# A change to a kernel

A Trainium2 kernel in Tile. Each change is traced through the code before it is run; then its result is given, and at the end why.

## The inputs

From the reference program:

~~~python
D_MODEL = 1024
BATCH = 1
SEQ = 1024
DEPTH = 1
D_ATTN = D_MODEL // 2
HEAD_DIM_A = 64
N_HEADS_A = D_ATTN // HEAD_DIM_A
DILATED_BRANCHES = ((128, 1), (512, 4), (2048, 16))
BAND_BLOCK = 128
D_MLSTM = D_MODEL // 2
N_HEADS_M = 4
HEAD_DIM_M = D_MLSTM // N_HEADS_M
CONV_WIDTH = 4
MLSTM_CHUNK = 128
D_MIX = D_ATTN + D_MLSTM
PROJ_WIDTHS = (D_ATTN, D_ATTN, D_ATTN, D_MLSTM, D_MLSTM, D_MLSTM, N_HEADS_M, N_HEADS_M)
N_EXPERTS = 32
TOP_K = 4
D_EXPERT = D_MODEL
SWIGLU_LIMIT = 7.0
SWIGLU_ALPHA = 1.702
MOE_BLOCK = 128
DEEPNORM_ALPHA = (2 * DEPTH) ** 0.25
DEEPNORM_BETA = (8 * DEPTH) ** -0.25
LN_EPS = 1e-5
RMS_EPS = 1e-6
kernel_name = "hymba_dilated_mlstm_moe_deepnorm"
~~~

The reference program's inputs, by name, type and shape:

~~~text
x: float32 [1, 1024, 1024]
w_in: float32 [1, 1024, 3080]
conv_w: float32 [1, 4, 512]
conv_b: float32 [1, 512]
w_mq: float32 [1, 4, 128, 128]
w_mk: float32 [1, 4, 128, 128]
b_igate: float32 [1, 4]
b_fgate: float32 [1, 4]
mnorm_g: float32 [1, 512]
w_out: float32 [1, 1024, 1024]
ln1_g: float32 [1, 1024]
ln1_b: float32 [1, 1024]
w_router: float32 [1, 1024, 32]
b_router: float32 [1, 32]
w_gate: float32 [1, 32, 1024, 1024]
b_gate: float32 [1, 32, 1024]
w_up: float32 [1, 32, 1024, 1024]
b_up: float32 [1, 32, 1024]
w_down: float32 [1, 32, 1024, 1024]
b_down: float32 [1, 32, 1024]
ln2_g: float32 [1, 1024]
ln2_b: float32 [1, 1024]
~~~

## The kernel

This version passes the check below. Parts that the changes do not touch are left out, as marked.

~~~python
from contextlib import ExitStack
import numpy as np
import concourse.bass as bass
import concourse.tile as tile
from concourse import mybir
from concourse.bass import ds
F32 = mybir.dt.float32
F32R = mybir.dt.float32r
BF = mybir.dt.bfloat16
I32 = mybir.dt.int32
U32 = mybir.dt.uint32
AF = mybir.ActivationFunctionType
OP = mybir.AluOpType
AX = mybir.AxisListType
PSUM = bass.MemoryType.PSUM
DRAM = bass.MemoryType.DRAM
SP = mybir.EngineType.SP
POOL = mybir.EngineType.Pool
S = 1024
D = 1024
NT = S // 128
E = 32
TOPK = 4
ALPHA = 2.0 ** 0.25
# ... lines 25 to 30 stand in the diff
CAP = [sum(128 // FOLDS[u] for u in b) for b in BLOCKS]
XC = 1
# ... lines 33 to 38 stand in the diff
def make_consts():
    p = np.arange(128)[:, None]
    cols = {}
    cols["ident"] = (p == np.arange(128)[None]).astype(np.float32)
    cols["iota_m0"] = np.broadcast_to(1 + np.arange(128)[None], (128, 128))
    cols["iota_m1"] = np.broadcast_to(129 + np.arange(128)[None], (128, 128))
    cols["iota_f"] = np.broadcast_to(129 + np.arange(128)[None] % 32, (128, 128))
    cols["iota_w"] = np.broadcast_to(129 + np.arange(128)[None] % 64, (128, 128))
    cols["upper"] = (p < np.arange(128)[None]).astype(np.float32)
    cols["maskT"] = np.where(p <= np.arange(128)[None], 0.0, NEG)
    cols["iota_e"] = np.broadcast_to(np.arange(E)[None], (128, E))
    cols["revkey"] = np.broadcast_to(E - 1 - np.arange(E)[None], (128, E))
    cols["revcol"] = E - 1 - p % E
    blk = np.arange(128)[None]
    cols["iota_blk"] = np.where(blk // E == p // E, blk % E, -1)
    cols["pcol"] = p
    cols["dum_m"] = 1024 + p
    cols["dum_f"] = 1024 + p % 32
    cols["dum_w"] = 1024 + p % 64
    cols["mul_m"] = np.ones((128, 1))
    cols["mul_f"] = np.full((128, 1), 4)
    cols["mul_w"] = np.full((128, 1), 2)
    cols["add_m"] = np.zeros((128, 1))
    cols["add_f"] = p // 32
    cols["add_w"] = p // 64
    cols["e_col"] = p % E
# ... lines 65 to 70 stand in the diff
        v = np.asarray(v, np.float32)
        CONST_COLS[k] = (off, v.shape[1])
        off += v.shape[1]
        parts.append(v)
    q = np.arange(128)[:, None]
    c = np.arange(1024)[None]
    d = q + 128 * (7 - c // 128) - c % 128
    cnt = ((d >= 0) & (d <= 128)).astype(int) + ((d >= 0) & (d <= 512) & (d % 4 == 0)) + ((d >= 0) & (d % 16 == 0))
    amask = np.where(cnt > 0, np.log(np.maximum(cnt, 1)), NEG).astype(np.float32)
    rows = np.zeros((4, 2, S), np.float32)
    rows[:, 0] = (np.arange(S) % 128 != 0)
    rows[:, 1] = np.where(np.arange(S) % 128 == 0, NEG, 0.0)
    return np.ascontiguousarray(np.concatenate(parts, 1)), amask, rows
CONSTS, AMASK, GROWS = make_consts()
class Build:
    def __init__(self, nc, tc, I, out):
        self.nc, self.tc, self.I, self.out = nc, tc, I, out
    def split(self, hi, lo, src):
        self.nc.scalar.copy(hi, src)
        self.lastv = self.nc.vector.tensor_tensor(lo, src, hi.bitcast(F32), op=OP.subtract)
    def after(self, later, earlier, kind=mybir.DependencyClass.NoSync):
        self.tc.add_manual_dep(later.ins, earlier.ins.name,
                               mybir.DependencyInfo(kind, mybir.DependencyReason.DATA), reason="order")
    def log_exp_tables(self, last):
        load = self.nc.scalar.preload_act_table_set("natural_log_exp_and_others")
        self.after(load, last)
        return load
    def run(self):
        nc, tc, I = self.nc, self.tc, self.I
        self.dram = tc.alloc_tile_pool(name="dram", bufs=1, space=DRAM)
        self.cp = tc.alloc_tile_pool(name="const", bufs=1)
        cst = self.cp.tile([128, CONSTS.shape[1]], F32, name="cst")
        self.cst = cst
        self.C = {k: cst[:, o:o + n] for k, (o, n) in CONST_COLS.items()}
# ... lines 105 to 107 left out
    def mixer(self):
        nc, tc, I, C = self.nc, self.tc, self.I, self.C
        dram = self.dram
        hs = self.hs = dram.tile([1152, D], F32, name="hs")
        acc = self.acc = dram.tile([1152, D], F32, name="acc")
# ... lines 113 to 118 left out
        mixd = dram.tile([S, D], F32, name="mixd")
# ... lines 120 to 122 left out
        bsp = self.bsp = dram.tile([E, 3, 2, D], BF, name="bsp")
        bsf = self.bsf = dram.tile([E, 4, 3, 2, 256], BF, name="bsf")
        ident = C["ident"]
# ... lines 126 to 129 left out
        self.pq = tc.alloc_tile_pool(name="pq1", bufs=1, side="right")
        n_raw, n_ch = 3, 4
        def chunk(shape, name):
            n = int(np.prod(shape[1:]))
            pad = [128] + shape[1:-1] + [1040 * shape[-1] // n]
            raw = self.pq.tile(shape, F32, name="wraw", bufs=n_raw, padded_shape=pad)
            hi = self.pq.tile(shape, F32R, name="whi", bufs=n_ch, padded_shape=pad)
            lo = self.pq.tile(shape, F32R, name="wlo", bufs=n_ch, padded_shape=pad)
            return raw, hi, lo
        def ev_tok(dst):
            def f(t, accs):
                e = self.pq.tile([128, 512], F32, name="ev", tag="ev", bufs=4)
# ... lines 142 to 145 left out
        ch = None
        for k in range(8):
            if k % 2 == 0:
                ch = chunk([128, 2, 512], "v")
            raw, hi, lo = ch
            xr = self.pq.tile([128, S], F32, name="wraw", bufs=3, padded_shape=[128, 1040])
            nc.sync.dma_start(raw[:, k % 2], I["w_in"][k * 128:(k + 1) * 128, 1024:1536])
            for hs_ in ([slice(0, 512), slice(512, S)] if k == 0 else [slice(0, S)]):
                nc.sync.dma_start(xr[:, hs_], I["xT"][k * 128:(k + 1) * 128, hs_])
            if k == 1:
                nc.sync.dma_start(self.cst, I["consts"])
            self.split(hi[:, k % 2], lo[:, k % 2], raw[:, k % 2])
            self.split(xh[:, k, 0:512], xl[:, k, 0:512], xr[:, 0:512])
            self.split(xh[:, k, 512:], xl[:, k, 512:], xr[:, 512:])
            for t in range(NT):
                ts_ = slice(t * 128, (t + 1) * 128)
                for i, (a, b) in enumerate(((xh, hi), (xh, lo), (xl, hi))):
# ... lines 163 to 167 left out
        ps = tc.alloc_tile_pool(name="mps", bufs=1, space=PSUM, reuse_waits="tile")
        n_acc = 4
        def load_group(c0, width):
            hi, lo = [], []
            for j in range(4):
                raw, h, l = chunk([128, 2, width], "w")
                nc.sync.dma_start(raw, I["w_in"][j * 256:(j + 1) * 256, c0:c0 + width].rearrange(
                    "(k p) f -> p k f", p=128))
                self.split(h, l, raw)
                hi.append(h)
                lo.append(l)
            return hi, lo
        def s_group(c0, width, evict):
            hi, lo = load_group(c0, width)
            half = width if width <= 512 else width // 2
            nh = width // half
            for t in range(NT):
                accs = [ps.tile([128, half], F32, name="acc", bufs=n_acc, padded_shape=[128, 512])
                        for _ in range(nh)]
                ts_ = slice(t * 128, (t + 1) * 128)
                for k in range(8):
                    wh, wl = hi[k // 2][:, k % 2, :], lo[k // 2][:, k % 2, :]
                    for i, (a, b) in enumerate(((xh, wh), (xh, wl), (xl, wh))):
                        for n in range(nh):
                            nc.tensor.matmul(accs[n], a[:, k, ts_], b[:, n * half:(n + 1) * half],
                                             start=(k == 0 and i == 0), stop=(k == 7 and i == 2))
                evict(t, accs)
        def w_tile(w_at, n, evict):
            a_ = ps.tile([128, 512], F32, name="acc", bufs=n_acc)
            ns = slice(n * 512, (n + 1) * 512)
            for k in range(8):
                wh, wl = w_at(k)
                for i, (w, x) in enumerate(((wh, xh), (wh, xl), (wl, xh))):
                    nc.tensor.matmul(a_, w, x[:, k, ns], start=(k == 0 and i == 0), stop=(k == 7 and i == 2))
            evict(a_)
        def w_group(c0, evict):
            hi, lo = load_group(c0, 512)
            for f in range(4):
                fs = slice(f * 128, (f + 1) * 128)
                for n in range(2):
                    w_tile(lambda k: (hi[k // 2][:, k % 2, fs], lo[k // 2][:, k % 2, fs]), n,
                           lambda a_: evict(f, n, a_))
        pg = tc.alloc_tile_pool(name="pg", bufs=1)
        mg = pg.tile([128, 512], F32, name="mg")
        nc.sync.dma_start(mg, I["mnorm_g"].to_broadcast([128, 512]))
        bg = pg.tile([128, 8], F32, name="bg")
        nc.sync.dma_start(bg, I["b_if"].to_broadcast([128, 8]))
        gtok = pg.tile([128, NT, 8], F32, name="gtok")
        def ev_om(t, accs):
            so = pg.tile([128, 512], F32, name="so", bufs=2)
            nc.scalar.activation(so[:, :260], accs[0], AF.Sigmoid)
            nc.scalar.activation(so[:, 260:], accs[1][:, :252], AF.Sigmoid)
# ... lines 220 to 224 left out
        nc.sync.dma_start(cw, I["conv_wT"].rearrange("(f p) j -> p f j", p=128))
        cb = pg.tile([128, 4, 1], F32, name="cb")
        nc.sync.dma_start(cb, I["conv_b"].rearrange("(f p) j -> p f j", p=128))
        xms = {}
        def ev_xm(f, n, a_):
# ... lines 230 to 234 left out
            if n == 1:
                y = pg.tile([128, S], F32, name="cy", bufs=2)
                nc.vector.tensor_scalar(y, xm[:, 0:S], cw[:, f, 0:1], None, op0=OP.mult)
                for j in range(1, 4):
                    nc.vector.scalar_tensor_tensor(y, xm[:, j:j + S], cw[:, f, j:j + 1], y,
                                                   op0=OP.mult, op1=OP.add)
                s_ = pg.tile([128, S], F32, name="cs", bufs=1)
                sig = nc.scalar.activation(s_, y, AF.Sigmoid, bias=cb[:, f, :])
                if f == 3:
                    self.tables = self.log_exp_tables(sig)
                nc.vector.scalar_tensor_tensor(y, y, cb[:, f, :], s_, op0=OP.add, op1=OP.mult)
                nc.sync.dma_start(xcT[f * 128:(f + 1) * 128, :], y)
# ... lines 247 to 252 stand in the diff
            if j < 2:
                nc.vector.tensor_tensor(bt, bt, b3[:, j], op=OP.subtract)
        for j in range(3):
            nc.sync.dma_start(bsp[:, j], b3[:, j])
            for g in range(4):
                nc.sync.dma_start(bsf[:, g, j], b3[:, j, g * 256:(g + 1) * 256])
        gr = pg.tile([4, 2, S], F32, name="gr")
        nc.sync.dma_start(gr, I["grows"])
        ip = pg.tile([4, S], F32, name="ip")
        fp = pg.tile([4, S], F32, name="fp")
        for g, dst in ((0, ip), (1, fp)):
# ... lines 264 to 272 left out
        self.after(nc.scalar.activation(ga, ga, AF.Exp, scale=-1.0), self.tables)
# ... lines 274 to 278 left out
        mm = pg.tile([4, 1 + NT], F32, name="mm")
        nc.vector.memset(mm[:, 0:1], 0.0)
        nc.vector.tensor_tensor_scan(mm[:, 1:], fp[:, 127::128], gb[:, 127::128], 0.0,
                                     op0=OP.max, op1=OP.add)
        r3 = lambda t_: t_.rearrange("h (c l) -> h c l", c=NT)
        mprev = mm[:, 0:NT, None].to_broadcast([4, NT, 128])
        nc.vector.tensor_tensor(r3(fp), r3(fp), mprev, op=OP.max)
# ... lines 286 to 288 left out
        nc.vector.tensor_tensor(r3(ga), r3(fp), mprev, op=OP.subtract)
        nc.scalar.activation(ga, ga, AF.Exp, scale=-1.0)
# ... lines 291 to 295 left out
        nc.scalar.activation(st[64:68], gb, AF.Exp, scale=-1.0)
        nc.vector.tensor_tensor(r3(ip), r3(ip), r3(fp)[:, :, 127:128].to_broadcast([4, NT, 128]),
# ... lines 298 to 311 left out
        def qk_proj(j):
            hi, lo = [], []
            for g in range(2):
                raw, h, l = chunk([128, 4, 2, 128], "qk")
                for w in range(2):
                    nc.sync.dma_start(raw[:, :, w], I["w_in"][g * 512:(g + 1) * 512,
                                                            w * 512 + j * 128:w * 512 + (j + 1) * 128].rearrange(
                        "(k p) f -> p k f", p=128))
                self.split(h, l, raw)
                hi.append(h)
                lo.append(l)
            for w, dst, scale in ((0, qd, 0.125), (1, kd, 1.0)):
                for n in range(2):
                    ns = slice(n * 512, (n + 1) * 512)
                    def evict(a_):
                        h_ = self.pq.tile([128, 512], F32R, name="qh", tag="ev", bufs=4)
                        l_ = self.pq.tile([128, 512], F32R, name="ql", tag="ev", bufs=4)
                        nc.scalar.activation(h_, a_, AF.Copy, scale=scale)
                        nc.vector.scalar_tensor_tensor(l_, a_, scale, h_.bitcast(F32), op0=OP.mult, op1=OP.subtract)
# ... lines 331 to 333 left out
                    w_tile(lambda k: (hi[k // 4][:, k % 4, w], lo[k // 4][:, k % 4, w]), n, evict)
        po = tc.alloc_tile_pool(name="po", bufs=1, reuse_waits="tile")
        am = po.tile([128, S], F32, name="am")
        nc.sync.dma_start(am, I["amask"])
# ... lines 338 to 352 left out
        self.pq = tc.alloc_tile_pool(name="pq2", bufs=1, side="right", reuse_waits="tile")
        n_raw, n_ch = 2, 2
        ps.release()
        ps = tc.alloc_tile_pool(name="aps", bufs=1, space=PSUM, reuse_waits="tile")
# ... lines 357 to 360 left out
        nc.sync.dma_start(wq, I["w_mq"].rearrange("h e f -> e h f"))
        nc.sync.dma_start(wk, I["w_mk"].rearrange("h e f -> e h f"))
        Ct = pm.tile([128, 4, 129], F32, name="Ct")
        maskT = C["maskT"][:, None, :].to_broadcast([128, 4, 128])
        def mlstm(c):
            cs = slice(c * 128, (c + 1) * 128)
# ... lines 367 to 380 left out
            nc.scalar.activation(qT, qp, AF.Copy, scale=128 ** -0.5)
# ... lines 382 to 419 left out
            for h in range(4):
                nc.scalar.activation(sq, num[:, h, 0:128], AF.Square, scale=sm[:, 1, h:h + 1],
# ... lines 422 to 441 left out
        def scores(o, g):
            P = {}
            rl = pt_.tile([128, 4, 2], F32, name="rl", bufs=3)
            for i in range(4 * g, 4 * g + 4):
                nk = (i + 1) * 128
                off = S - nk
                for h in range(2):
# ... lines 449 to 451 left out
                    for n, a in enumerate(range(0, nk, 512)):
# ... lines 453 to 465 left out
        def values(j, o, g, P, rl):
            oT = ps.tile([128, 512], F32, name="pv", bufs=1)
            nk = 4 * g + 4
            for k in range(nk):
# ... lines 470 to 472 left out
                for h in range(2):
# ... lines 474 to 481 left out
                    pT.append(t)
                for h in range(2):
                    nc.tensor.matmul(oT[64 * h:64 * h + 64, (4 - n) * 128:], o["v"][:, k, 64 * h:64 * h + 64],
                                     pT[h][:, :n].rearrange("p a b -> p (a b)"), start=k == 0, stop=k == nk - 1,
                                     skip_group_check=True)
# ... lines 487 to 512 left out
        pw = tc.alloc_tile_pool(name="pw", bufs=1, side="right", reuse_waits="tile")
        woh = pw.tile([128, 8, D], F32R, name="woh")
        wol = pw.tile([128, 8, D], F32R, name="wol")
        for k in range(8):
            raw = pw.tile([128, D], F32, name="woraw", bufs=2)
            nc.sync.dma_start(raw, I["w_out"][k * 128:(k + 1) * 128, :])
            self.split(woh[:, k, :], wol[:, k, :], raw)
        px = tc.alloc_tile_pool(name="px", bufs=1, side="right", reuse_waits="tile")
# ... lines 521 to 524 left out
        self.pk = tc.alloc_tile_pool(name="pk", bufs=1, reuse_waits="tile")
        self.ph = tc.alloc_tile_pool(name="ph", bufs=1, reuse_waits="tile")
        pc = tc.alloc_tile_pool(name="pc", bufs=1, reuse_waits="tile")
        tiles = []
        def load_tile(t):
            ts_ = slice(t * 128, (t + 1) * 128)
            mx = px.tile([128, D], F32, name="mixt", bufs=2)
            nc.sync.dma_start(mx, mixd[ts_, :])
            xt = px.tile([128, D], F32, name="xt", bufs=2)
            nc.sync.dma_start(xt, I["x"][ts_, :])
            tiles.append((mx, xt))
        load_tile(0)
        wr = pc.tile([128, 8, E], F32, name="wr")
        nc.sync.dma_start(wr, I["w_router"].rearrange("(k p) e -> p k e", p=128))
        br = pc.tile([128, E], F32, name="br")
        nc.sync.dma_start(br, I["b_router"].to_broadcast([128, E]))
        g1 = pc.tile([128, D], F32, name="g1")
        b1 = pc.tile([128, D], F32, name="b1")
        nc.sync.dma_start(g1, I["ln1_g"].to_broadcast([128, D]))
        nc.sync.dma_start(b1, I["ln1_b"].to_broadcast([128, D]))
        bdr = pc.tile([128, D], F32, name="bdr")
        nc.gpsimd.memset(bdr[0:32], 0.0)
        for j in range(1, 4):
            nc.sync.dma_start(bdr[32 * j:32 * j + 32], I["b_down"])
        bdh = self.bdh = self.ph.tile([128, D], F32R, name="bdh")
        bdl = self.bdl = self.ph.tile([128, D], F32R, name="bdl")
        self.split(bdh, bdl, bdr)
        self.route_init()
        zr = pc.tile([128, D], F32, name="zr")
# ... lines 554 to 557 left out
        def mixed(t):
            if t:
                load_tile(t)
            mh = px.tile([128, 8, 128], F32R, name="mh", bufs=2)
            ml = px2.tile([128, 8, 128], F32R, name="ml", bufs=2)
            for g in range(2):
# ... lines 564 to 566 left out
                self.split(mh[:, 4 * g:4 * g + 4], ml[:, 4 * g:4 * g + 4], tp)
            mT[t] = mh, ml
        def project(t, n):
            if n == 0:
                zs[t] = px2.tile([128, D], F32, name="z", bufs=2)
            mh, ml = mT[t]
            ns = slice(n * 512, (n + 1) * 512)
            a_ = ps.tile([128, 512], F32, name=("acc", "s")[n], bufs=(n_acc, N_S)[n])
            for k in range(8):
                for i, (a, b) in enumerate(((mh, woh), (mh, wol), (ml, woh))):
# ... lines 577 to 579 left out
        def norm(t):
# ... lines 581 to 583 left out
            halves = [slice(g * 512, (g + 1) * 512) for g in range(2)]
            for g, ns in enumerate(halves):
# ... lines 586 to 592 left out
            self.rsqrt(mv[:, 2:3], mv[:, 1:2], pc, [128, 1], between=centred)
            hh = self.ph.tile([128, D], F32, name="hh", bufs=3)
# ... lines 595 to 597 left out
            hl.append(hh)
        def route(t):
            hT = pc.tile([128, 8, 128], F32, name="hT", bufs=2)
            for g in range(2):
# ... lines 602 to 604 left out
                nc.scalar.copy(hT[:, 4 * g:4 * g + 4], tp)
            lp = ps.tile([128, E], F32, name="pv", bufs=1, padded_shape=[128, 512])
            for k in range(8):
                nc.tensor.matmul(lp, hT[:, k], wr[:, k], start=k == 0, stop=k == 7)
# ... lines 609 to 626 left out
        px.release()
        pw.release()
        pc.release()
        def rest():
            self.residual(NT - 1, hl[NT - 1], self.ph, ps, True)
            self.ph.release()
            self.pd = tc.alloc_tile_pool(name="pd", bufs=1, reuse_waits="tile")
        return ps, rest
    def rsqrt(self, out, v, pool, shape, tables=None, between=lambda: None):
        nc = self.nc
        a = pool.tile(shape, F32, name="rs_a", bufs=2)
        b = pool.tile(shape, F32, name="rs_b", bufs=2)
        ln = nc.scalar.activation(a, v, AF.Ln)
        if tables is not None:
            self.after(ln, tables)
        nc.scalar.activation(b, a, AF.Exp, scale=-0.5)
        between()
# ... lines 644 to 647 left out
    def moe(self, ps, rest):
        nc, tc = self.nc, self.tc
        self.pr = tc.alloc_tile_pool(name="pr", bufs=1, side="right", reuse_waits="tile")
# ... lines 651 to 653 left out
        self.pd.release()
        pe.release()
        self.pr.release()
        self.finish()
        self.pk.release()
        ps.release()
    def route_init(self):
        nc, C, pk, ph = self.nc, self.C, self.pk, self.ph
        up = self.up = pk.tile([128, 128], BF, name="up")
        nc.vector.tensor_copy(up, C["upper"])
        ones = self.ones = pk.tile([128, 128], BF, name="ones")
# ... lines 665 to 670 stand in the diff
        aux = self.aux = pk.tile([128, NT, E, 6], BF, name="aux")
        for t in range(NT):
            nc.gpsimd.memset(aux[:, t, :, 0], float(t))
        nc.vector.tensor_copy(aux[:, :, :, 1], C["pcol"][:, None, :].to_broadcast([128, NT, E]))
        nc.gpsimd.memset(aux[:, :, :, 5], 1.0)
    def route_tile(self, t, lg, pool, ps):
        nc, C, cm = self.nc, self.C, self.cm
        mx = pool.tile([128, 8], F32, name="r_mx", bufs=2)
        ix = pool.tile([128, 8], U32, name="r_ix", bufs=2)
        nc.vector.max(mx, lg)
        nc.vector.max_index(ix, mx, lg)
# ... lines 682 to 684 left out
        nc.vector.tensor_tensor(oh, C["iota_e"][:, None, :].to_broadcast([128, TOPK, E]),
                                ixf[:, :, None].to_broadcast([128, TOPK, E]), op=OP.is_equal)
        mb = pool.tile([128, E], BF, name="r_mb", bufs=2)
        with nc.allow_low_precision("zeros and ones"):
# ... lines 689 to 691 left out
        nc.tensor.matmul(rk, self.ones, cm[:, t], start=False, stop=True)
# ... lines 693 to 703 left out
        gb = pool.tile([128, 3, E], BF, name="r_gb", bufs=2)
# ... lines 705 to 711 left out
        nc.tensor.transpose(tp, gr.rearrange("p a e -> p (a e)"), C["ident"])
        nc.scalar.copy(self.grT[:, t * 128:(t + 1) * 128], tp)
    def route_end(self, pool, ps):
        nc, C, pk = self.nc, self.C, self.pk
        c8 = pool.tile([128, 4, E], BF, name="r_c8")
        nc.vector.tensor_copy(c8, self.cm[:, NT:NT + 1].to_broadcast([128, 4, E]))
        cn = ps.tile([128, E + 1], F32, name="pv", bufs=1, padded_shape=[128, 512])
        nc.tensor.matmul(cn[:, 0:E], self.ones, c8[:, 0], start=True, stop=True)
        nc.tensor.matmul(cn[:, E:], c8.rearrange("p a e -> p (a e)"), self.ones[:, 0:1], start=True, stop=True)
# ... lines 721 to 723 left out
        nc.vector.scalar_tensor_tensor(key[:, 0:E], cnt[:, 0:E], float(E), C["revkey"], op0=OP.mult, op1=OP.add)
        nc.vector.scalar_tensor_tensor(key[:, E:E + 1], cnt[:, E:], float(E), C["revcol"], op0=OP.mult, op1=OP.add)
        big = pool.tile([128, E], F32, name="r_big")
        nc.vector.scalar_tensor_tensor(big, key[:, 0:E], key[:, E:E + 1], C["one_e"], op0=OP.is_gt, op1=OP.mult,
                                       accum_out=key[:, E + 1:])
        P = pool.tile([128, 128], F32R, name="r_P")
        nc.vector.tensor_scalar(P, C["iota_blk"], key[:, E + 1:], None, op0=OP.is_equal)
        P32 = P[0:E, 0:E].bitcast(F32)
        ep = ps.tile([1, E], F32, name="acc", bufs=1, padded_shape=[128, 512])
        nc.tensor.matmul(ep, C["e_col"][0:E], P32, start=True, stop=True)
        self.eid = pk.tile([1, E], I32, name="eid")
        nc.vector.tensor_copy(self.eid, ep)
        pp = [ps.tile([128, 4, 128], F32, name="s", bufs=N_S) for _ in range(2)]
        for t in range(NT):
            nc.tensor.matmul(pp[t // 4][:, t % 4], self.grT[:, t * 128:(t + 1) * 128], P, start=True, stop=True)
        rkp = self.rkp = pk.tile([128, NT, E], F32, name="rkp")
# ... lines 740 to 746 left out
        nc.gpsimd.tensor_copy(cc[:, 1], C["e_col"][0:E].to_broadcast([E, 128]))
# ... lines 748 to 750 left out
        self.cid = pk.tile([128, 2, E], F32, name="cid")
        nc.scalar.copy(self.cid, cp_)
    def residual(self, t, h, pool, ps, last=False):
        nc = self.nc
        ai = pool.tile([128, D], F32, name="ai", bufs=2)
        g = self.grT[:, t * 128:(t + 1) * 128]
        for n in range(2):
            ns = slice(n * 512, (n + 1) * 512)
# ... lines 759 to 761 left out
            if last:
# ... lines 763 to 765 left out
        if last:
            nc.gpsimd.tensor_scalar(h, h, ALPHA, None, op0=OP.mult)
            with self.tc.issue_after(self.gathered.ins):
                nc.gpsimd.tensor_tensor(ai, ai, h, op=OP.add)
        nc.scalar.dma_start(self.acc[t * 128:(t + 1) * 128, :], ai)
    def block(self, pool, kind, name, bufs):
        width = D // FOLDS[kind]
        return pool.tile([128, 256 if kind == "f" else D], F32, name=name + ("f" if kind == "f" else "m"),
                         bufs=bufs)[:, 0:width]
    def swiglu_gate(self, pe, kind, src):
        nc = self.nc
# ... lines 777 to 788 stand in the diff
        h = self.block(pe, kind, "u", 2)
        o = 0
# ... lines 791 to 798 stand in the diff
        nu = len(blocks)
        lp = ps.tile([128, nu, 6], F32, name=name, bufs=2, padded_shape=[128, 64, 8])
        for u, kind in enumerate(blocks):
            io = C[f"iota_m{u}" if kind == "m" else "iota_" + kind]
            sl = pe.tile([128, NT, 128], BF, name="sel", bufs=2)
            nc.vector.tensor_tensor(sl, io[:, None, :].to_broadcast([128, NT, 128]),
                                    rkp[:, :, p:p + 1].to_broadcast([128, NT, 128]), op=OP.is_equal)
            for t in range(NT):
                nc.tensor.matmul(lp[:, u], sl[:, t], aux[:, t, p], start=t == 0, stop=t == NT - 1)
        return self.slot_cols(pe, lp, blocks)
    def slot_cols(self, pe, lp, blocks):
        nc, C = self.nc, self.C
# ... lines 811 to 813 left out
        for u, kind in enumerate(blocks):
# ... lines 815 to 817 left out
            nc.vector.scalar_tensor_tensor(a[:, 7:8], a[:, 5:6], 1.0, C["dum_" + kind], op0=OP.subtract, op1=OP.mult)
            nc.vector.tensor_tensor(a[:, 6:7], a[:, 6:7], a[:, 7:8], op=OP.subtract)
            self.columns = nc.vector.scalar_tensor_tensor(idx[:, u:u + 1], a[:, 6:7], C["mul_" + kind],
                                                          C["add_" + kind], op0=OP.mult, op1=OP.add)
            nc.vector.tensor_reduce(gate[:, u:u + 1], a[:, 2:5], axis=AX.X, op=OP.add)
        return idx, gate
    def rows(self, d, kind):
        return d.rearrange("r (c f) -> (r c) f", c=FOLDS[kind])
    def gather(self, pe, idx, u, kind):
        xg = self.block(pe, kind, "x", 2)
        self.gathered = self.nc.gpsimd.indirect_dma_start(xg, None, self.rows(self.hs, kind),
                                                          bass.IndirectOffsetOnAxis(ap=idx[:, u:u + 1], axis=0))
        return xg
    def scatter(self, idx, u, kind, y):
        self.nc.gpsimd.indirect_dma_start(self.rows(self.acc, kind),
                                          bass.IndirectOffsetOnAxis(ap=idx[:, u:u + 1], axis=0), y, None,
                                          compute_op=OP.add)
    def flip(self, pe, ps, kind, x, name, tag="tr"):
        nc, ident = self.nc, self.C["ident"]
        n = 8 // FOLDS[kind]
        if kind != "m":
            if kind == "f":
# ... lines 840 to 845 left out
                    nc.tensor.transpose(tp[:, j], x[:, j * 128:(j + 1) * 128], ident)
                nc.scalar.copy(t, tp)
            return t, [fill]
        nb = 2 if name == "x" else 1
        hi = pe.tile([128, 8, 128], F32R, name=name + "h", bufs=nb)
        lo = pe.tile([128, 8, 128], F32R, name=name + "l", bufs=nb)
        def fill(g):
            tp = ps.tile([128, 4, 128], F32, name=tag, bufs=2)
            for j in range(4):
                nc.tensor.transpose(tp[:, j], x[:, (4 * g + j) * 128:(4 * g + j + 1) * 128], ident)
# ... lines 856 to 893 stand in the diff
        nc.sync.dma_start(brow, self.bsf[ds(v, 1)].rearrange("e g j w f -> (e g j) w f"))
        nc.tensor.matmul(fold.rearrange("p w f -> p (w f)"), self.grp, brow.rearrange("p w f -> p (w f)"),
                         start=True, stop=False, skip_group_check=True)
    def experts(self, pe, ps, rest):
        nc, tc, I = self.nc, self.tc, self.I
        aux, rkp, eid = self.aux, self.rkp, self.eid
        n_pos = len(ORDER)
        ev, sl, xg, xT, gt, hd, hT, pr, pd_ = {}, {}, {}, {}, {}, {}, {}, {}, {}
        blocks = [BLOCKS[p] for p in ORDER]
        mm = lambda: [ps.tile([128, 512], F32, name="mm", bufs=4) for _ in range(2)]
        fold = lambda: ps.tile([128, 2, 256], F32, name="fold", bufs=2)
        half = lambda: [fold().rearrange("p w f -> p (w f)")]
        def prep(i, name="tr"):
            p = ORDER[i]
            ev[i] = nc.values_load(eid[0:1, p:p + 1], engines=[SP, POOL] if i == 0 else [SP], min_val=0, max_val=E - 1)
            sl[i] = self.slots(pe, ps, aux, rkp, p, blocks[i], name)
            xg[i] = [self.gather(pe, sl[i][0], u, k) for u, k in enumerate(blocks[i])]
        def flips(i, src, dst, name, tag="tr"):
            todo = []
            dst[i] = []
            for u, k in enumerate(blocks[i]):
                t, steps = self.flip(pe if name == "x" else self.pd, ps, k, src[i][u], name, tag)
# ... lines 916 to 939 stand in the diff
            hd[i] = [self.swiglu_up(self.pd, k, pr[i][1, u], gt[i][u]) for u, k in enumerate(blocks[i])]
        def down(i, c):
# ... lines 942 to 949 stand in the diff
                y = self.block(self.pd, k, "y", 1)
                o = 0
                for a in pd_[i][u]:
                    nc.scalar.activation(y[:, o:o + a.shape[-1]], a, AF.Copy, scale=gate[:, u:u + 1])
                    o += a.shape[-1]
                self.scatter(idx, u, k, y)
        def do(todo, n):
            for _ in range(min(n, len(todo))):
# ... lines 958 to 964 stand in the diff
            with tc.issue_after(self.gathered.ins):
                early.append(load(0, 0, 1, nc.gpsimd))
                early.append(load(0, 1, 0, nc.gpsimd))
        with tc.issue_after(self.columns.ins):
            prep(1, "pT")
        early[0] = self.split_chunk(pe, early[0], flips(0, xg, xT, "x", "pT"))
        with tc.issue_after(self.lastv.ins):
            rest()
        ps.release()
        ps = tc.alloc_tile_pool(name="eps", bufs=1, space=PSUM, reuse_waits="tile")
        for i in range(n_pos + 1):
            here = i < n_pos
            th = flips(i - 1, hd, hT, "h") if i else []
# ... lines 978 to 985 left out
            if i == n_pos - 1:
                self.gb = self.pk.tile([128, 2, D], F32, name="gb")
                nc.sync.dma_start(self.gb[:, 0], I["ln2_g"].to_broadcast([128, D]))
                nc.sync.dma_start(self.gb[:, 1], I["ln2_b"].to_broadcast([128, D]))
            tx = flips(i + 1, xg, xT, "x") if i + 1 < n_pos else []
# ... lines 991 to 1003 left out
                down(i - 1, 1)
            if i + 2 < n_pos:
                with tc.issue_after(self.lastv.ins):
                    prep(i + 2)
        put(n_pos - 1)
        return ps
    def spill(self, pe, ps):
        nc, tc, I, C = self.nc, self.tc, self.I, self.C
        aux, rkp, cntb, eid_f = self.aux, self.rkp, self.cid[:, 0], self.cid[:, 1]
        px = tc.alloc_tile_pool(name="px", bufs=1, reuse_waits="tile")
# ... lines 1014 to 1020 stand in the diff
            nc.vector.tensor_reduce(num, cmp_, axis=AX.X, op=OP.add)
            one = px.tile([128, E], F32, name="xone")
            nc.vector.memset(one, 1.0)
            end = px.tile([128, E], F32, name="xend")
            nc.vector.tensor_tensor_scan(end, one, num, 0.0, op0=OP.mult, op1=OP.add)
            beg = px.tile([128, E], F32, name="xbeg")
            nc.vector.tensor_tensor(beg, end, num, op=OP.subtract)
            cb = px.tile([128, E], F32, name="xcb")
            nc.vector.scalar_tensor_tensor(cb, beg, -32.0, C["cap"], op0=OP.mult, op1=OP.add)
            it = px.tile([128, 1], F32, name="xit")
            nc.vector.memset(it, 0.0)
            ni = px.tile([1, 1], I32, name="xni")
            nc.vector.tensor_copy(ni, end[0:1, E - 1:E])
        n = nc.values_load(ni[0:1, 0:1], min_val=0, max_val=160)
        with tc.For_i(0, n):
            oh = px.tile([128, E], F32, name="xoh")
            sc = px.tile([128, E], F32, name="xsc")
            nc.vector.tensor_scalar(oh, beg, it, None, op0=OP.is_le)
            nc.vector.tensor_scalar(sc, end, it, None, op0=OP.is_gt)
            nc.vector.tensor_tensor(oh, oh, sc, op=OP.mult)
            b = px.tile([128, 2], F32, name="xb")
            nc.vector.tensor_tensor(sc, oh, cb, op=OP.mult)
            nc.vector.tensor_reduce(b[:, 0:1], sc, axis=AX.X, op=OP.add)
            nc.vector.scalar_tensor_tensor(b[:, 0:1], it, 32.0, b[:, 0:1], op0=OP.mult, op1=OP.add)
            nc.vector.tensor_tensor(sc, oh, eid_f, op=OP.mult)
            nc.vector.tensor_reduce(b[:, 1:2], sc, axis=AX.X, op=OP.add)
# ... lines 1047 to 1053 stand in the diff
            nc.vector.tensor_scalar(rc, rc, b[:, 0:1], 128.0, op0=OP.subtract, op1=OP.add)
            ax = px.tile([128, NT, 6], BF, name="xax")
            for j in range(6):
                nc.vector.tensor_tensor(r3, aux[:, :, :, j], oh[:, None, :].to_broadcast([128, NT, E]), op=OP.mult)
                af = px.tile([128, NT], F32, name="xaf", bufs=2)
                nc.vector.tensor_reduce(af, r3, axis=AX.X, op=OP.add)
                nc.vector.tensor_copy(ax[:, :, j], af)
            sl = pe.tile([128, NT, 128], BF, name="sel", bufs=2)
            nc.vector.tensor_tensor(sl, C["iota_f"][:, None, :].to_broadcast([128, NT, 128]),
                                    rc[:, :, None].to_broadcast([128, NT, 128]), op=OP.is_equal)
            lp = ps.tile([128, 1, 6], F32, name="tr", bufs=2, padded_shape=[128, 64, 8])
            for t in range(NT):
                nc.tensor.matmul(lp[:, 0], sl[:, t], ax[:, t], start=t == 0, stop=t == NT - 1)
# ... lines 1067 to 1085 stand in the diff
            nc.vector.tensor_scalar(it, it, 1.0, None, op0=OP.add)
        px.release()
    def finish(self):
        nc, tc, I = self.nc, self.tc, self.I
        pf = tc.alloc_tile_pool(name="pf", bufs=1, reuse_waits="tile")
        one = pf.tile([1, 1], F32, name="f_one")
        tables = self.log_exp_tables(nc.scalar.copy(one, self.C["one_e"][0:1, 0:1]))
        g2, b2 = self.gb[:, 0], self.gb[:, 1]
        zs, mvs = [], []
        for t in range(0, NT, 2):
            st = pf.tile([128, 2, 2, 6], F32, name="f_st", bufs=4)
            mv = pf.tile([128, 2, 4], F32, name="f_mv", bufs=4)
            for j in range(2):
                z = pf.tile([128, D], F32, name="fz", bufs=8)
                nc.sync.dma_start(z, self.acc[(t + j) * 128:(t + j + 1) * 128, :])
                zs.append(z)
# ... lines 1102 to 1107 left out
            mvs.append(mv)
        for t, z in enumerate(zs):
            mv = mvs[t // 2][:, t % 2]
            nc.scalar.activation(z, z, AF.Identity, bias=mv[:, 3:4], scale=mv[:, 2:3])
# ... lines 1112 to 1115 left out
_INS = ["x", "xT", "w_in", "conv_wT", "conv_b", "w_mq", "w_mk", "b_if", "mnorm_g", "w_out", "ln1_g", "ln1_b",
        "w_router", "b_router", "w_gate", "w_up", "w_down", "b_gu", "b_down", "ln2_g", "ln2_b",
        "consts", "amask", "grows"]
def layout(inputs):
    a = {k: np.asarray(v) for k, v in inputs.items()}
    r = {}
    r["x"] = a["x"].reshape(S, D)
    r["xT"] = r["x"].T
# ... lines 1124 to 1127 left out
    r["b_if"] = np.concatenate([a["b_igate"], a["b_fgate"]], axis=1)
    r["mnorm_g"] = a["mnorm_g"].reshape(1, 512)
    r["w_out"] = a["w_out"][0]
    for k in ("ln1_g", "ln1_b", "ln2_g", "ln2_b"):
        r[k] = a[k].reshape(1, D)
    r["w_router"] = a["w_router"][0]
    r["b_router"] = a["b_router"].reshape(1, E)
    r["w_gate"], r["w_up"], r["w_down"] = a["w_gate"][0], a["w_up"][0], a["w_down"][0]
    r["b_gu"] = np.stack([a["b_gate"][0], a["b_up"][0]], axis=1)
    r["b_down"] = a["b_down"][0]
    r["consts"], r["amask"], r["grows"] = CONSTS, AMASK, GROWS
    return {k: np.ascontiguousarray(r[k]) for k in _INS}
def kernel(**inputs):
# ... lines 1141 to 1144 left out
    for name, a in layout(inputs).items():
        arrays["in_" + name] = a
        aps[name] = nc.dram_tensor("in_" + name, a.shape, mybir.dt.from_np(a.dtype), kind="ExternalInput").ap()
    out = nc.dram_tensor("out", (S, D), F32, kind="ExternalOutput").ap()
# ... lines 1149 to 1151 left out
    return r.results[0]["out"].reshape(1, S, D)
~~~

## The check

Each version is built for the chip and then run in the instruction-level simulator with its race detector on. The run must end, and the outputs must be finite and agree with the reference within bounds. A version can fail by a data race, a semaphore race, a deadlock, NaN or inf, wrong values, a read of memory that it has not written, or a refusal by the build. The simulator fills memory that was never written with NaN and refuses most reads of bytes that still belong to an earlier tile. Tile gives a tile its slot at its first write; tiles of one tag take their slots in the order in which the code first writes them, while other ready work may be reordered; a deadlock over slots is found when the kernel is built.

## Change 1, to the kernel above

~~~diff
--- before.py
+++ after.py
@@ -25,6 +25,8 @@
 LN_EPS = 1e-5
 RMS_EPS = 1e-6
 NEG = -1.0e30
+LIMIT = 7.0
+GATE_MAX = float(LIMIT / (1.0 + np.exp(-1.702 * LIMIT)))
 C_IG = 3072
 FOLDS = {"m": 1, "w": 2, "f": 4}
 BLOCKS = [("m", "m")] + [("m", "w")] * 2 + [("m", "f")] * 13 + [("m",)] * 16
@@ -33,6 +35,8 @@
 N_PTS = 3
 N_S = 3
 N_PT = 2
+N_RAW = 14
+N_SPLIT = 7
 ORDER = [p for i in range(14) for p in (16 + i, i)] + [14, 30, 15, 31]
 FIN = ["gg", "vg", "gg", "vv", "vg", "vv", "vv", "vv"]
 CONST_COLS = {}
@@ -65,6 +69,8 @@
     cols["one_e"] = np.ones((128, E))
     cols["cap"] = np.broadcast_to(np.array(CAP)[None], (128, E))
     cols["grp"] = np.where(p // 3 == np.arange(128)[None] // 32, 1, 0)
+    cols["grw"] = np.where(p // 3 == np.arange(128)[None] // 64, 1, 0)
+    cols["odd"] = p % 2
     cols["it32"] = np.broadcast_to(32 * np.arange(E)[None], (128, E))
     off, parts = 0, []
     for k, v in cols.items():
@@ -247,6 +253,7 @@
         w_group(1536, ev_xm)
         bt = pg.tile([2 * E, D], F32, name="bt")
         nc.sync.dma_start(bt, I["b_gu"].rearrange("e w f -> (e w) f"))
+        nc.vector.tensor_scalar(bt, bt, C["odd"][0:2 * E], None, op0=OP.add)
         b3 = pg.tile([2 * E, 3, D], BF, name="b3")
         for j in range(3):
             nc.vector.tensor_copy(b3[:, j], bt)
@@ -665,6 +672,8 @@
         nc.vector.memset(ones, 1.0)
         self.grp = pk.tile([12, 128], BF, name="grp")
         nc.vector.tensor_copy(self.grp, C["grp"][0:12])
+        self.grw = pk.tile([6, 128], BF, name="grw")
+        nc.vector.tensor_copy(self.grw, C["grw"][0:6])
         self.grT = ph.tile([128, S], F32R, name="grT")
         self.cm = ph.tile([128, NT + 1, E], BF, name="cm")
         nc.vector.memset(self.cm[:, 0], 0.0)
@@ -777,12 +786,8 @@
         t = self.block(pe, kind, "s", 1 if kind == "f" else 2)
         o = 0
         for a in src:
-            sl = slice(o, o + a.shape[-1])
-            o = sl.stop
-            g = pe.tile([128, 512], F32, name="g", bufs=2)[:, 0:a.shape[-1]]
-            nc.vector.tensor_scalar(g, a, 7.0, None, op0=OP.min)
-            nc.scalar.activation(t[:, sl], g, AF.Sigmoid, scale=1.702)
-            nc.gpsimd.tensor_tensor(t[:, sl], g, t[:, sl], op=OP.mult)
+            nc.scalar.activation(t[:, o:o + a.shape[-1]], a, AF.Gelu_apprx_sigmoid)
+            o += a.shape[-1]
         return t
     def swiglu_up(self, pe, kind, src, t):
         nc = self.nc
@@ -791,8 +796,8 @@
         for a in src:
             sl = slice(o, o + a.shape[-1])
             o = sl.stop
-            nc.vector.tensor_scalar(h[:, sl], a, -7.0, 7.0, op0=OP.max, op1=OP.min)
-            self.last = nc.vector.scalar_tensor_tensor(h[:, sl], h[:, sl], 1.0, t[:, sl], op0=OP.add, op1=OP.mult)
+            nc.vector.tensor_scalar(h[:, sl], a, 1.0 - LIMIT, 1.0 + LIMIT, op0=OP.max, op1=OP.min)
+            self.last = nc.vector.scalar_tensor_tensor(h[:, sl], t[:, sl], GATE_MAX, h[:, sl], op0=OP.min, op1=OP.mult)
         return h
     def slots(self, pe, ps, aux, rkp, p, blocks, name):
         nc, C = self.nc, self.C
@@ -856,38 +861,50 @@
             self.split(hi[:, 4 * g:4 * g + 4], lo[:, 4 * g:4 * g + 4], tp)
         return (hi, lo), [lambda: fill(0), lambda: fill(1)]
     def load_chunk(self, w, v, c, queue):
-        raw = self.pr.tile([128, 4, D], F32, name="raw", bufs=3)
-        queue.dma_start(raw, w[ds(v, 1), c * 512:(c + 1) * 512, :].rearrange("e (ko p) f -> p (e ko) f", p=128))
-        return raw
-    def split_chunk(self, pe, raw, between=()):
-        hi = pe.tile([128, 4, D], F32R, name="whi", bufs=2)
-        lo = pe.tile([128, 4, D], F32R, name="wlo", bufs=2)
-        for k in range(4):
-            self.split(hi[:, k], lo[:, k], raw[:, k])
+        raws = []
+        for k in range(4 * c, 4 * c + 4):
+            raw = self.pr.tile([128, D], F32, name="raw", bufs=N_RAW)
+            queue.dma_start(raw, w[ds(v, 1), k * 128:(k + 1) * 128, :].rearrange("e p f -> p (e f)"))
+            raws.append(raw)
+        return raws
+    def split_chunk(self, pe, raws, between=()):
+        his, los = [], []
+        for raw in raws:
+            hi = pe.tile([128, D], F32R, name="whi", bufs=N_SPLIT)
+            lo = pe.tile([128, D], F32R, name="wlo", bufs=N_SPLIT)
+            self.split(hi, lo, raw)
+            his.append(hi)
+            los.append(lo)
             if between:
                 between.pop(0)()
-        return raw, hi, lo
-    def product(self, kind, x, outs, chunk, c, first):
+        return raws, his, los
+    def product(self, x, outs, chunk, c, first):
         nc = self.nc
-        raw, hi, lo = chunk
+        _, hi, lo = chunk
         for k in range(4):
             kk = 4 * c + k
-            if kind != "m":
-                n, m, w = 8 // FOLDS[kind], 128 // FOLDS[kind], D // FOLDS[kind]
-                for g in range(FOLDS[kind]):
-                    nc.tensor.matmul(outs[0][m * g:m * g + m], x[:, kk % n, (kk // n) * m:(kk // n) * m + m],
-                                     raw[:, k, g * w:(g + 1) * w], start=first and kk == 0, stop=kk == 7,
-                                     skip_group_check=True)
-                continue
             for i, (a, b) in enumerate(((x[0], hi), (x[0], lo), (x[1], hi))):
                 for n in range(2):
-                    nc.tensor.matmul(outs[n], a[:, kk], b[:, k, n * 512:(n + 1) * 512],
+                    nc.tensor.matmul(outs[n], a[:, kk], b[k][:, n * 512:(n + 1) * 512],
                                      start=first and kk == 0 and i == 0, stop=kk == 7 and i == 2)
-    def gate_bias(self, kind, outs, brow, w):
+    def product_folded(self, kind, x, out, raws, first):
+        nc = self.nc
+        n, m, w = 8 // FOLDS[kind], 128 // FOLDS[kind], D // FOLDS[kind]
+        for kk, raw in enumerate(raws):
+            for g in range(FOLDS[kind]):
+                nc.tensor.matmul(out[m * g:m * g + m], x[:, kk % n, (kk // n) * m:(kk // n) * m + m],
+                                 raw[:, g * w:(g + 1) * w], start=first and kk == 0, stop=kk == 7,
+                                 skip_group_check=True)
+    def bias_pair(self, outs, brow, w):
         for n in range(2):
-            out = outs[n] if kind == "m" else outs[0][64 * n:64 * n + 64]
-            self.nc.tensor.matmul(out, self.ones[0:3, 0:out.shape[0]], brow[:, w, n * 512:(n + 1) * 512],
-                                  start=True, stop=False, skip_group_check=kind != "m")
+            self.nc.tensor.matmul(outs[n], self.ones[32 * n:32 * n + 3], brow[32 * n:32 * n + 3, w], start=True,
+                                  stop=False)
+    def bias_half(self, pe, out, v, w):
+        brow = pe.tile([6, 512], BF, name="browf", bufs=1)
+        for n in range(2):
+            self.nc.sync.dma_start(brow[3 * n:3 * n + 3], self.bsp[ds(v, 1), :, w, n * 512:(n + 1) * 512].rearrange(
+                "e j f -> (e j) f"))
+        self.nc.tensor.matmul(out, self.grw, brow, start=True, stop=False, skip_group_check=True)
     def fold_bias(self, pe, fold, v):
         nc = self.nc
         brow = pe.tile([12, 2, 256], BF, name="browf", bufs=1)
@@ -916,24 +933,36 @@
                 dst[i].append(t)
                 todo += steps
             return todo
+        def folded(i):
+            return [(u, k) for u, k in enumerate(blocks[i]) if k != "m"]
         def gate_up(i, w, c):
             if w == 0 and c == 0:
                 pr[i] = {}
-                self.brow = None
-                for u, k in enumerate(blocks[i]):
-                    if k == "f":
+                self.brow = pe.tile([35, 2, 512], BF, name="brow", bufs=1)
+                for n in range(2):
+                    nc.sync.dma_start(self.brow[32 * n:32 * n + 3],
+                                      self.bsp[ds(ev[i], 1), :, :, n * 512:(n + 1) * 512].rearrange(
+                                          "e j w f -> (e j) w f"))
+            ch = early.pop(0) if early else load(i, w, c, nc.sync)
+            ch = ch if type(ch) is tuple else self.split_chunk(pe, ch)
+            if c:
+                for u, k in folded(i):
+                    if k == "w":
+                        pr[i][w, u] = half()
+                        self.bias_half(pe, pr[i][w, u][0], ev[i], w)
+                    elif w == 0:
                         t = fold()
                         self.fold_bias(pe, t, ev[i])
                         pr[i][0, u], pr[i][1, u] = [t[:, 0]], [t[:, 1]]
-                self.brow = pe.tile([3, 2, D], BF, name="brow", bufs=1)
-                nc.sync.dma_start(self.brow, self.bsp[ds(ev[i], 1)].rearrange("e j w f -> (e j) w f"))
-            ch = early.pop(0) if early else load(i, w, c, nc.sync)
-            ch = ch if type(ch) is tuple else self.split_chunk(pe, ch)
+                    self.product_folded(k, xT[i][u], pr[i][w, u][0], held.pop() + ch[0], False)
+            elif folded(i):
+                held.append(ch[0])
             for u, k in enumerate(blocks[i]):
-                if c == 0 and k != "f":
-                    pr[i][w, u] = mm() if k == "m" else half()
-                    self.gate_bias(k, pr[i][w, u], self.brow, w)
-                self.product(k, xT[i][u], pr[i][w, u], ch, c, False)
+                if k == "m":
+                    if c == 0:
+                        pr[i][w, u] = mm()
+                        self.bias_pair(pr[i][w, u], self.brow, w)
+                    self.product(xT[i][u], pr[i][w, u], ch, c, False)
         def act_gate(i):
             gt[i] = [self.swiglu_gate(self.pd, k, pr[i][0, u]) for u, k in enumerate(blocks[i])]
         def act_up(i):
@@ -942,8 +971,14 @@
             if c == 0:
                 pd_[i] = [{"m": mm, "w": half, "f": lambda: [fold()[:, 0]]}[k]() for k in blocks[i]]
             ch = self.split_chunk(pe, load(i, 2, c, nc.sync))
+            if c:
+                for u, k in folded(i):
+                    self.product_folded(k, hT[i][u], pd_[i][u][0], held.pop() + ch[0], True)
+            elif folded(i):
+                held.append(ch[0])
             for u, k in enumerate(blocks[i]):
-                self.product(k, hT[i][u], pd_[i][u], ch, c, True)
+                if k == "m":
+                    self.product(hT[i][u], pd_[i][u], ch, c, True)
         def put(i):
             idx, gate = sl[i]
             for u, k in enumerate(blocks[i]):
@@ -958,7 +993,7 @@
                 todo.pop(0)()
         def load(i, w, c, queue):
             return self.load_chunk(I[("w_gate", "w_up", "w_down")[w]], ev[i], c, queue)
-        early = []
+        early, held = [], []
         with tc.high_priority(300):
             prep(0, "pT")
             early.append(load(0, 0, 0, nc.sync))
@@ -1014,7 +1049,7 @@
         with tc.issue_after(self.last.ins):
             over = px.tile([128, E], F32, name="over")
             nc.vector.tensor_tensor(over, cntb, C["cap"], op=OP.subtract)
-            cmp_ = self.pr.tile([128, 4, D], F32, name="raw", bufs=3)[:, 0].rearrange("p (a b) -> p a b", a=E)
+            cmp_ = self.pr.tile([128, D], F32, name="raw", bufs=N_RAW).rearrange("p (a b) -> p a b", a=E)
             nc.vector.tensor_tensor(cmp_, over[:, :, None].to_broadcast([128, E, E]),
                                     C["it32"][:, None, :].to_broadcast([128, E, E]), op=OP.is_gt)
             num = px.tile([128, E], F32, name="xnum")
@@ -1047,7 +1082,7 @@
             ei = px.tile([1, 1], I32, name="xei")
             nc.vector.tensor_copy(ei, b[0:1, 1:2])
             v = nc.values_load(ei[0:1, 0:1], engines=[SP], min_val=0, max_val=E - 1)
-            r3 = self.pd.tile([128, 512], F32, name="g", bufs=2)[:, 0:NT * E].rearrange("p (t e) -> p t e", t=NT)
+            r3 = px.tile([128, NT, E], F32, name="xr3")
             rc = px.tile([128, NT], F32, name="xrc")
             nc.vector.tensor_tensor(r3, rkp, oh[:, None, :].to_broadcast([128, NT, E]), op=OP.mult)
             nc.vector.tensor_reduce(rc, r3, axis=AX.X, op=OP.add)
@@ -1067,19 +1102,17 @@
             idx, gate = self.slot_cols(pe, lp, ("f",))
             x, steps = self.flip(pe, ps, "f", self.gather(pe, idx, 0, "f"), "x")
             steps[0]()
-            def chunk(w, c):
-                return self.load_chunk(w, v, c, nc.sync), None, None
+            def matrix(w):
+                return self.load_chunk(w, v, 0, nc.sync) + self.load_chunk(w, v, 1, nc.sync)
             fold = ps.tile([128, 2, 256], F32, name="fold", bufs=2)
             self.fold_bias(pe, fold, v)
             for w, name in ((0, "w_gate"), (1, "w_up")):
-                for c in range(2):
-                    self.product("f", x, [fold[:, w]], chunk(I[name], c), c, False)
+                self.product_folded("f", x, fold[:, w], matrix(I[name]), False)
             h = self.swiglu_up(self.pd, "f", [fold[:, 1]], self.swiglu_gate(self.pd, "f", [fold[:, 0]]))
             hT, steps = self.flip(self.pd, ps, "f", h, "h")
             steps[0]()
             yp = ps.tile([128, 2, 256], F32, name="fold", bufs=2)[:, 0]
-            for c in range(2):
-                self.product("f", hT, [yp], chunk(I["w_down"], c), c, True)
+            self.product_folded("f", hT, yp, matrix(I["w_down"]), True)
             y = self.block(self.pd, "f", "y", 1)
             nc.scalar.activation(y, yp, AF.Copy, scale=gate[:, 0:1])
             self.scatter(idx, 0, "f", y)
~~~

### Trace

1. Hunks in order.
   - Constants: `LIMIT`, `GATE_MAX`, `N_RAW = 14`, `N_SPLIT = 7`; columns `grw` (128 wide) and `odd` (1 wide).
   - `bt`: one more DVE add before the `b3` split.
   - `route_init`: a `grw` tile of [6,128] BF in `pk`.
   - `swiglu_gate`/`swiglu_up`: one activation replaces three instructions; the clamp is shifted; tag `g` goes.
   - `load_chunk`/`split_chunk`: one tile per 128 rows, tags `raw`, `whi`, `wlo`.
   - `product` is divided into `product` and `product_folded`; the bias becomes `bias_pair` (rows 0 and 32) and `bias_half` (tag `browf`).
   - `gate_up`/`down`: folded blocks run at c=1 with `held`.
   - `spill`: `cmp_`, `r3` and `matrix`.

2. Is the up path still the same function? `bt` has rows `(e w)`, so odd partitions of its 64 are w=1, the up bias. `C["odd"][0:2 * E]` is a [64,1] fp32 SBUF pointer scalar at partition 0, the same quadrant as `bt`. `CONST_COLS` is built by the loop over `cols`, and the `consts` DMA at k=1 brings it in long before. The product then holds u+1, and clipping to [-6, 8] gives clip(u,-7,7)+1. The 1 is applied once: the old `1.0` add has gone from `scalar_tensor_tensor`. `spill` takes its bias from `bsf`, written from the same `b3`, and uses the same `swiglu_up`. The two agree.

3. And the gate? The old value was m·sigmoid(1.702m) with m=min(g,7). The function named Gelu_apprx_sigmoid is x·sigmoid(1.702x). For g above 7 it is increasing, so min with `GATE_MAX` = 7/(1+exp(-11.914)) gives the old value; below 7 the min does nothing, negatives included. The Trainium skill on ScalarE activations lists a separate table set for this approximation, and a load is placed ahead of each activation that needs one. ACT reads PSUM legally and writes fp32 to SBUF `t`. In `swiglu_up` both tensor inputs of the second op, `t` and `h`, are SBUF tiles at partition 0; the `h` clamp precedes it as a tracked dependency. The removed GpSimd multiply took only its own waits away.

4. Chunk tiles. `w[ds(v, 1), k * 128:(k + 1) * 128, :]` is [1,128,1024]; "e p f -> p (e f)" joins a size-1 dim to f, giving [128,1024], the shape of `raw`. Chunk c=0 takes k=0..3 and c=1 takes k=4..7. In `product`, kk=4c+k and `b[k]` is the right tile: c=1, k=3 gives kk=7 and stop. In `product_folded`, eight raws give kk=0..7; "f" has n=2, m=32, w=256, so kk=7 reads `x[:, 1, 96:128]`; "w" has n=4, m=64, w=512, so kk=7 reads `x[:, 3, 64:128]`. Both are the old indices.

5. Can the slots run out? At the start `early` holds three chunks, 12 raws of 14; `split_chunk` on `early[0]` returns a tuple, which `type(ch) is tuple` recognises, while the other two are lists and get split. `flips(0, ...)` is for `ORDER[0]` = 16, one "m", two steps; `if between` stops after two. A folded block keeps four raws from c=0 to c=1 and needs four more, 8 of 14. `whi` takes 4 per chunk of 7, and each chunk's "m" product is issued in the same call as its split, so three tiles run ahead and the fourth waits for products already ahead of it. `matrix` needs 8 of 14.

6. Does `held.pop()` return the right half? `blocks` has at most one non-"m" entry per position, so there is one push at c=0 and one pop at c=1. Neighbouring folded positions occur only once: `ORDER[27]` = 13 and `ORDER[28]` = 14, where `down(27)` and `gate_up(28)` could interleave. A nested order pops correctly; a crossed one would swap halves. Most of the main loop, lines 978 to 985 and 991 to 1003, is left out, so this stays open; even three chunks there need 12 raws of 14. No printed line shows a crossing.

7. `bias_pair`: `brow` is [35,2,512]; the two DMAs write partitions 0-2 and 32-34, and the matmuls read exactly those, so the unwritten rows 3-31 are never touched. `self.ones` has 128 written partitions. Both operands start at the same 32n, a legal row tile. Could the two row tiles meet in a bank? `outs[0]` and `outs[1]` are separate [128,512] fp32 tiles, one bank each, and the Trainium skill's PSUM page restricts different row tiles only inside one bank. The following K=128 products into `outs[1]` use the whole array; matmuls start and complete in program order by the TensorE page. Here start=True covers all 128 partitions and 512 columns, so the later start=False products add.

8. `bias_half`: `grw` rows 0-2 select columns 0-63 and rows 3-5 select 64-127. `brow[0:3]` holds features 0-511 and `brow[3:6]` features 512-1023, matching `out[m * g:m * g + m]` with `raw[:, g * w:(g + 1) * w]`. The DMA slice [1,3,512] becomes [3,512]. A DMA may start at partition 3. The tag `browf` is 1024 bytes per partition in both shapes. `grw` is written from `C["grw"][0:6]` in `route_init`, before any expert.

9. Late PSUM writes. The "w" or "f" fold tile is now first written at c=1 by its bias. `pr[i][w, u]` is set there for "w" at each w, and for "f" at w=0 for both halves. For `down`, first=True gives start at kk=0 for each g, clearing 2 or 1 quadrants of its own. Two `fold` slots suffice: a "w" block has pr[0] and pr[1], and its down tile comes after the activations have read them. The "f" neighbours 27 and 28 use one each.

10. Space. `raw` goes from 48 to 56 KiB; `whi` plus `wlo` from 64 to 56 KiB, so `pr` and `pe` together hold level. `brow` falls from 4 to 2 KiB; `g` frees 4 KiB in `pd`, while `xr3` adds 1 KiB in `px`. `const` grows 516 bytes and `pk` 256. The mixer's total cannot be formed.

11. `spill`: `cmp_` is [128,1024] viewed as [128,32,32]. `xr3` is written by the multiply before each reduce. `fold[:, w]` and `yp` are passed as plain APs, as `product_folded` expects.

12. No fault follows from printed lines. The riskiest new access is the row-32 bias matmul, closed by the separate banks of `mm()` and by the exact partitions the `brow` DMAs fill. What remains is the unseen order around `held` and the small growth of `const`. The forecast is a pass.

Verdict before the run: it passes the check (chance of passing: 83 in 100).

### Result

The version deadlocked.

~~~text
DeadlockException: Deadlock detected!
Tile hh_6732 (needed by I-6862, InstTensorCopy from kernel.py::95) is waiting for a slot of tag 'hh' (without tag= or offset=, a tile's tag is its name) of pool 'pd' (bufs=1); all of that tag's slots are held by hh_6730.
Tile tr_6929 (needed by I-6930, InstMatmult from kernel.py::860) is waiting for a slot of tag 'tr' (without tag= or offset=, a tile's tag is its name) of pool 'eps' (bufs=2); all of that tag's slots are held by tr_6857, tr_6864.
Tile whi_7098 (needed by I-7100, InstTensorCopy from kernel.py::95) is waiting for a slot of tag 'whi' (without tag= or offset=, a tile's tag is its name) of pool 'pe' (bufs=7); all of that tag's slots are held by whi_7009, whi_7013, whi_7017, whi_7021, whi_7086, whi_7090, whi_7094.
Tile raw_7404 (needed by I-7405, InstDMACopy from kernel.py::867) is waiting for a slot of tag 'raw' (without tag= or offset=, a tile's tag is its name) of pool 'pr' (bufs=14); all of that tag's slots are held by raw_7084, raw_7189, raw_7191, raw_7193, raw_7195, raw_7267, raw_7269, raw_7271, raw_7273, raw_7338, raw_7340, raw_7342, raw_7344, raw_7402.
If the tiles on a line above must be live at the same time, raise bufs= for their tag or give some of them another tag.
  line 1182, in kernel: with tile.TileContext(nc) as tc:
~~~

## Trying a fix

`ORDER[1]` = 0 has blocks ("m", "m"), and its hidden state is flipped with `nb = 1`, so hh_6732 waits for hh_6730. The last readers of hh_6730 are the u=0 products of `down(1, 1)`, which need all four splits of that chunk. The splits of `down(1, 0)`, whi_7009 to whi_7021, stay live because their u=1 products need hh_6732. So 4 + 4 = 8 slots of `whi` must exist together, and likewise of `wlo`. `N_SPLIT = 7` gives seven: whi_7086, whi_7090 and whi_7094 fit, whi_7098 does not, and the circle closes. The `tr` and `raw` lines are work queued behind it. Step 5 overlooked the held u=1 products. The repair has to supply eight; a second `hh` slot would cost extra space. `N_RAW = 12` pays for the added splits.

~~~diff
--- before.py
+++ after.py
@@ -36,6 +36,6 @@
 N_S = 3
 N_PT = 2
-N_RAW = 14
-N_SPLIT = 7
+N_RAW = 12
+N_SPLIT = 8
 ORDER = [p for i in range(14) for p in (16 + i, i)] + [14, 30, 15, 31]
 FIN = ["gg", "vg", "gg", "vv", "vg", "vv", "vv", "vv"]
~~~

With eight splits, the u=0 products of both chunks finish, hh_6730 is released, and the u=1 products follow. Space stays level with the kernel before the change: `raw` 48 KiB plus splits 64 KiB. Twelve raws hold the three early chunks exactly, and a folded block or `matrix` needs eight. Remaining risks are the unseen order around `held` at positions 27 and 28, which even nested needs only twelve, and any later fault that this deadlock hid. Chance of passing: 87 in 100.

The patched version passed the check.

The run confirms that eight split slots break the cycle; the patched version was not run on a chip. It cures the fault with no added order. It gives up two raw slots, the run-ahead beyond 12 that the change had introduced. No run tried `N_SPLIT = 8` with 14 raws, so the need for `N_RAW = 12` is not proven. Eight split slots are also not the only possible repair: a second slot for both `hh` and `hl` would let the u=1 products of `down(1, 0)` run before the next chunk is split, and it would take 8 KiB, as much as the eighth `whi` and `wlo` take; no run tried it. The forecast's level space covers `raw`, `whi` and `wlo` alone; `const` and `pk` still grow.

## Why change 1 failed

The rule comes from the stated slot behaviour: a tile waits until a slot of its tag is released, and a cycle of such waits stops the build. With one `hh` slot, a position with two "m" blocks must finish both `down` chunks for its first block before the second block's first product can run.

The kernel before the change was protected by its `bufs=2` split tiles of four 128-row parts each, which held two whole chunks, eight parts.

On a chip. The build stops while the instructions are being ordered, so no program exists and nothing reaches a chip.

The trace in hindsight. Step 5 went wrong: "`whi` takes 4 per chunk of 7, and each chunk's "m" product is issued in the same call as its split, so three tiles run ahead and the fourth waits for products already ahead of it." It assumed those products could always run. It looked at `ORDER[0]` = 16, a single "m", and never at `ORDER[1]` = 0, whose blocks are `("m", "m")`. Being earlier in the code does not help a product whose operand still waits for a slot.

Step 10 compared `whi` plus `wlo` only in KiB: the fall from 64 to 56 is one `whi` and one `wlo` part fewer than the two whole chunks held before. Step 12 therefore named the wrong riskiest place, and its "No fault follows from printed lines" is false: `BLOCKS`, `ORDER`, `nb`, `N_SPLIT` and `down` are all printed, and the cycle follows from them.

To carry over. When a whole-chunk buffer is cut into smaller tiles with a new slot count, trace the position with the most blocks sharing a chunk, and count the tiles live while a one-slot operand such as `hh` passes from one block to the next. Here that needs two full chunks.
